# A change to a kernel

A Trainium2 kernel in raw Bass. Each change is traced through the code before it is run; then its result is given, and at the end why.

## The inputs

From the reference program:

~~~python
D_MODEL = 1024
BATCH = 1
SEQ = 512
DEPTH = 1
D_POOL = D_MODEL // 2
POOL_WINDOWS = (2, 4, 8, 16)
N_POOL_GROUPS = len(POOL_WINDOWS)
POOL_GROUP_DIM = D_POOL // N_POOL_GROUPS
V_HEAD_DIM = 64
N_HEADS = (D_MODEL // 2) // V_HEAD_DIM
D_ATTN = N_HEADS * V_HEAD_DIM
D_MIX = D_POOL + D_ATTN
QK_NOPE_DIM = 64
QK_ROPE_DIM = 32
QK_DIM = QK_NOPE_DIM + QK_ROPE_DIM
Q_LORA_RANK = D_MODEL // 4
KV_LORA_RANK = D_MODEL // 8
ROPE_THETA = 10000.0
Q_BLOCK = 128
D_IN_PROJ = D_POOL + Q_LORA_RANK + KV_LORA_RANK + QK_ROPE_DIM
N_EXPERTS = 32
TOP_K = 4
D_EXPERT = D_MODEL
SWIGLU_ALPHA = 1.702
SWIGLU_LIMIT = 7.0
MOE_BLOCK = 128
RMS_EPS = 1e-6
H_A = 4
DK_A = 128
DV_A = 128
W_A = H_A * DV_A
CONV_W = 4
CHUNK = 64
H_B = 4
R_KV = 128
DV_B = 128
W_B = H_B * DV_B
H_IDX = 8
D_IDX = 64
TOPK_MAX = 256
N_BUCKETS = 32
MAX_EXACT = 16
MAX_DIST = 128
EPS = 1e-6
SPLITS = (3 * W_A, W_A, H_A, H_A, H_B * R_KV, R_KV, W_B, H_IDX * D_IDX, D_IDX, H_IDX)
D_IN = 3792
def setup_inputs(seed=0):
    out = dict(first_inputs(seed))
    for name, value in second_inputs(seed + 1).items():
        if name != "x":
            out[name + "_2"] = value
    return out
def setup_inputs(seed=0):
    import zlib
    import numpy as np
    out = dict(_drawn_inputs(seed))
    spreads = {}
    factors = {'b_gate_up': 8.0,
     'b_down': 8.0,
     'b_ada_2': 4.433,
     'g_gdn_2': 14.35,
     'g_kv_2': 8.0,
     'rel_bias_2': 2.917,
     'g_post_2': 3.882}
    for name, (base, spread) in spreads.items():
        noise = np.random.default_rng([zlib.crc32(name.encode()), seed]).standard_normal(out[name].shape)
        drawn = base * np.exp(spread * noise) if base else spread * noise
        out[name] = __import__('jax').numpy.asarray(drawn.astype(out[name].dtype))
    for name, factor in factors.items():
        out[name] = (out[name] * factor).astype(out[name].dtype)
    return out
~~~

## The kernel

This version passes the check below. Parts that the changes do not touch are left out, as marked.

~~~python
import math
from contextlib import ExitStack
import numpy as np
import concourse.bass as bass
from concourse import mybir
P = 128
F32, BF16, F16 = mybir.dt.float32, mybir.dt.bfloat16, mybir.dt.float16
F32R = mybir.dt.float32r
I32, U32 = mybir.dt.int32, mybir.dt.uint32
ALU = mybir.AluOpType
ACT = mybir.ActivationFunctionType
AX = mybir.AxisListType.X
S, D = 512, 1024
T, KT = S // P, D // P
# ... lines 15 to 25 left out
SUM_BANKS = (2, 3, 1, 0, 4, 5, 6, 7)
BY_TENSOR = (10, 11, 12, 14, 15)
BY_VECTOR = tuple(n for n in range(16) if n not in BY_TENSOR)
RAW, PARTS = 4, 6
EARLY = 4
HA, HB, HI, DI = 4, 4, 8, 64
D_IN2 = 3792
# ... lines 33 to 39 stand in the diff
                  ("g_out_pool", 4), ("g_out_attn", 4), ("c", 8), ("g_pre", 8), ("b_ada", 16),
                  ("g_gdn", 1), ("g_kv2", 1), ("conv", 48)):
    VEC[_name] = _at
    _at += _n
NVEC = _at
CON = {}
_at = 0
for _name, _n in (("ident", P), ("ones", P), ("upper", P), ("strict", P), ("negmask", P), ("iota", P),
# ... lines 48 to 52 left out
def constants():
    c = np.zeros((P, NCON), np.float32)
    p = np.arange(P)
    part, free = p[:, None], p[None, :]
    def put(name, value, n):
        c[:, CON[name]:CON[name] + n] = value
    put("ident", part == free, P)
    put("ones", 1.0, P)
    put("upper", part <= free, P)
    put("strict", part < free, P)
# ... lines 63 to 73 left out
    levels = np.zeros((P, 9 * P), np.float32)
# ... lines 75 to 110 left out
def build(nc, a, out):
    with ExitStack() as ctx:
        sems, stages = {}, []
        def sig(name):
            if name not in sems:
                sems[name] = nc.alloc_semaphore(f"{name}_{len(stages)}")
            return sems[name]
# ... lines 118 to 122 left out
        ring = ctx.enter_context(nc.sbuf_tensor("ring", [P, RING], F32))
# ... lines 124 to 133 left out
        bank = [ctx.enter_context(nc.psum_tensor(f"bank{n}", [P, 512], F32)) for n in range(8)]
# ... lines 135 to 176 left out
    def link(self, ins):
        self.n += 1
        ins.then_inc(self.sem, 1)
        self.eng.wait_ge(self.sem, self.n)
def newton(nc, chain, y, v, tmp):
    chain.link(nc.vector.scalar_tensor_tensor(out=tmp, in0=v, scalar=-0.5, in1=y, op0=ALU.mult, op1=ALU.mult))
    chain.link(nc.vector.tensor_tensor(tmp, tmp, y, ALU.mult))
    return nc.vector.scalar_tensor_tensor(out=y, in0=tmp, scalar=1.5, in1=y, op0=ALU.add, op1=ALU.mult)
def first_block(nc, a, m):
    sig, bank, ring, rest, x = m["sig"], m["bank"], m["ring"], m["rest"], m["x"]
    keep = Place(rest, m["first_free"], REST)
    ident, ones = con(m, "ident", P), con(m, "ones", P)
# ... lines 189 to 246 left out
    total, place_k, extra, upto = (f[n] for n in ("total", "place_k", "extra", "upto"))
# ... lines 248 to 253 left out
    SCALE = QK ** -0.5
# ... lines 255 to 263 left out
    with nc.Block() as block:
        @block.sync
        def _(sp):
# ... lines 267 to 323 left out
        def _(pool):
# ... lines 325 to 330 left out
            for k in range(2):
                src = w_qr[:, k, :].rearrange("p (h c) -> p h c", h=H1)
                dst = w_swap[:, k, :].rearrange("p (h c) -> p h c", h=H1)
# ... lines 334 to 336 left out
            for g in range(GROUPS):
# ... lines 338 to 350 left out
                nc.gpsimd.tensor_tensor(pa, pa, uT[:, g, :], ALU.subtract).then_inc(sig("pool_diff"), 1)
# ... lines 352 to 366 left out
                chain.link(nc.gpsimd.tensor_copy(pick[r, :], con(m, "ident", P)[r, 32 * q:32 * q + 32]))
# ... lines 368 to 371 left out
        def _(act):
# ... lines 373 to 376 left out
            def rsqrt(k, y, v):
                act.wait_ge(sig("var_ready"), k + 1)
                chain.link(nc.scalar.activation(y, v, ACT.Ln))
                nc.scalar.activation(y, y, ACT.Exp, scale=-0.5).then_inc(sig("rsqrt_ready"), 1)
            rsqrt(0, ssi, ssv)
            act.wait_ge(sig("vecT_ready"), 1)
            nc.scalar.activation(silu_t, m["vecT"][:, VEC["c"]:VEC["c"] + 8], ACT.Exp, scale=-1.0).then_inc(sig("c_exp"), 1)
            for k in range(0, KT, 2):
                act.wait_ge(sig("hT_turned"), k + 1)
                nc.scalar.activation(hT[:, k, :], bank[k % 2][:], ACT.Copy, scale=col(m, "g_attn", k)).then_inc(sig("hT_ready0"), 1)
# ... lines 387 to 424 left out
            for i in range(N_ATT):
# ... lines 426 to 428 left out
                nc.scalar.activation(probs[:, i % 2, 0:keys(i)], bank[i % 2][:, 0:keys(i)], ACT.Exp,
                                     bias=rowmax[:, i:i + 1], scale=SCALE,
# ... lines 431 to 484 left out
            nc.scalar.activation(m["gates"], m["gates"], ACT.Exp).then_inc(sig("gates_exp"), 1)
        @block.tensor
        def _(pe):
            pe.wait_ge(sig("con_loaded"), 16)
            pe.wait_ge(sig("vec_loaded"), 16 * 13)
            nc.tensor.transpose(bank[7][:, 0:NVEC], vec[0:NVEC, :], ident[0:NVEC, 0:NVEC]).then_inc(sig("vec_turned"), 1)
# ... lines 491 to 682 left out
        def _(dve):
# ... lines 684 to 893 left out
def spread(ap, n):
    return ap.unsqueeze(len(ap.shape)).broadcast_to(list(ap.shape) + [n])
def repeat(ap, n):
    return ap.unsqueeze(1).broadcast_to([ap.shape[0], n] + list(ap.shape[1:]))
def load_chunk(sp, a, m, e, c, slot):
    dst = m["ring"][0:P, slot * 2048:(slot + 1) * 2048]
# ... lines 900 to 904 left out
def load_extra_chunk(sp, a, m, e, c):
    dst = m["ring"][0:P, c * 2048:(c + 1) * 2048]
    if c < 8:
        half, k = c // 4, 2 * (c % 4)
        w = a["w_gate_up"][0, e].rearrange("(k p) (g n) -> p k g n", p=P, g=2)
        dst = dst.rearrange("p (k g n) -> p k g n", k=2, g=2)
        for q in range(2):
            sp.dma_start(dst[:, q], w[:, k + q, :, half * 512:(half + 1) * 512]).then_inc(m["sig"](f"X_chunk_loaded{c}"), 16)
    else:
        k = 2 * (c - 8)
        w = a["w_down"][0, e].rearrange("(k p) n -> p k n", p=P)
        dst = dst.rearrange("p (k n) -> p k n", k=2)
# ... lines 917 to 925 left out
    V, f = nc.vector, m["f"]
# ... lines 927 to 931 left out
    chain.link(V.scalar_tensor_tensor(out=work, in0=slot, scalar=1.0, in1=repeat(con(m, "base0", E), T), op0=ALU.add, op1=ALU.add))
# ... lines 933 to 935 left out
        ins = V.tensor_tensor(by_choice[:, t], by_choice[:, t], repeat(work[:, t, :], TOPK), ALU.mult)
# ... lines 937 to 965 left out
        for n, part in enumerate(("_hi", "_lo")):
# ... lines 967 to 995 left out
def experts(nc, a, m):
    sig, bank, ring = m["sig"], m["bank"], m["ring"]
    f = m["f"]
    ident, iota = con(m, "ident", P), con(m, "iota", P)
# ... lines 1000 to 1007 left out
    def part(i, c):
# ... lines 1009 to 1015 left out
    with nc.Block() as block:
        @block.sync
        def _(sp):
# ... lines 1019 to 1056 left out
        def _(pool):
# ... lines 1058 to 1090 left out
        def _(act):
# ... lines 1092 to 1184 left out
        def _(pe):
# ... lines 1186 to 1326 left out
        def _(dve):
# ... lines 1328 to 1332 left out
            def make_lo(i, c, counts=1):
                dve.wait_ge(sig("hi_ready"), CHUNKS * i + c + 1)
                V.tensor_tensor(lo[part(i, c)], raw(c), hi[part(i, c)].bitcast(F32), ALU.subtract).then_inc(sig("lo_ready"), counts)
# ... lines 1336 to 1355 left out
            def rows_lo(n):
                for h in range(2):
                    dve.wait_ge(sig(f"xT_hi{h}"), n)
                    V.tensor_tensor(flat(xT_lo, h), bank[5 - h][:], flat(xT_hi, h).bitcast(F32), ALU.subtract).then_inc(sig(f"xT_lo{h}"), 1)
            def act_lo(h, n):
                dve.wait_ge(sig(f"actT_hi{h}"), n)
                V.tensor_tensor(flat(actT_lo, h), bank[4 + h][:], flat(actT_hi, h).bitcast(F32), ALU.subtract).then_inc(sig(f"actT_lo{h}"), 1)
# ... lines 1363 to 1459 left out
    sig, A, xn, c = m["sig"], nc.scalar, m["f"]["xn"], slice(t, t + 1)
# ... lines 1461 to 1466 left out
    sig, V, c = m["sig"], nc.vector, slice(t, t + 1)
    dve.wait_ge(sig(pre + "squares"), 2 * t + 2)
    chain.link(V.scalar_tensor_tensor(out=m["scale_at"][:, c], in0=m["square_x"][:, c], scalar=EPS, in1=m["square_xg"][:, c], op0=ALU.mult, op1=ALU.add))
    V.tensor_scalar(m["scale_at"][:, c], m["scale_at"][:, c], 1.0 / D, EPS * EPS, ALU.mult, ALU.add).then_inc(sig(pre + "scale_at"), 1)
def pool_root(nc, pool, m, pre, t):
    sig, c = m["sig"], slice(t, t + 1)
# ... lines 1473 to 1478 left out
def act_scaled(nc, act, m, pre, t):
    sig = m["sig"]
    act.wait_ge(sig(pre + "scale_xn"), t + 1)
    act.wait_ge(sig(pre + "squares"), 2 * t + 2)
    nc.scalar.activation(m["f"]["xn"][t], m["xg"][:, t, :], ACT.Copy, scale=m["scale_xn"][:, t:t + 1]).then_inc(sig(pre + "xn_ready"), 1)
def dve_scaled(nc, dve, m, pre, t):
    sig = m["sig"]
# ... lines 1486 to 1488 left out
    sig, xn = m["sig"], m["f"]["xn"]
# ... lines 1490 to 1495 left out
            ins = nc.tensor.transpose(m["bank"][SUM_BANKS[2 * t + h]][:, (k % 4) * P:(k % 4 + 1) * P], xn[t][:, k * P:(k + 1) * P], con(m, "ident", P))
# ... lines 1497 to 1500 left out
        ins = nc.scalar.activation(m["hT"][:, k, t * P:(t + 1) * P], m["bank"][SUM_BANKS[2 * t]][:, k * P:(k + 1) * P], ACT.Identity, bias=m["mod_shift"][:, k:k + 1], scale=m["mod_scale"][:, k:k + 1])
# ... lines 1502 to 1506 left out
        ins = nc.vector.tensor_scalar(m["hT"][:, k, t * P:(t + 1) * P], m["bank"][SUM_BANKS[2 * t + 1]][:, o], m["mod_scale"][:, k:k + 1], m["mod_shift"][:, k:k + 1], ALU.mult, ALU.add)
    return ins
def load_columns(sp, a, m, n):
    at = GROUPS2[n // 2] + 256 * (n % 2)
    dst = m["ring"][:, (n % 3) * 2048:(n % 3 + 1) * 2048].rearrange("p (k n) -> p k n", k=KT)
# ... lines 1512 to 1518 left out
    sig = m["sig"]
# ... lines 1520 to 1526 left out
    sig, f = m["sig"], m["f"]
# ... lines 1528 to 1541 left out
    sig, f = m["sig"], m["f"]
# ... lines 1543 to 1551 left out
def extra_act(nc, act, m, n):
    sig, bank, f = m["sig"], m["bank"], m["f"]
    xT, gate, sigm, actT, y, hot_gateT = (f[name] for name in ("xT", "gate", "sigm", "actT", "y", "hot_gateT"))
    act.sem_inc(sig("X_y_ready"), 1)
    with act.If(n > 0):
        wait_all_else(act, m)
        with act.Fori(0, n) as j:
# ... lines 1559 to 1561 left out
            for h in range(2):
                act.wait_ge(sig(f"X_gate_ready{h}"), j + 1)
                nc.scalar.activation(sigm[:, h, :], gate[:, h, :], ACT.Sigmoid, scale=ALPHA).then_inc(sig(f"X_sigm_ready{h}"), 1)
# ... lines 1565 to 1580 left out
def extra_pe(nc, pe, m, n):
    sig, bank, ring, f, ident = m["sig"], m["bank"], m["ring"], m["f"], con(m, "ident", P)
# ... lines 1583 to 1641 left out
    sig, bank, f, iota, x = m["sig"], m["bank"], m["f"], con(m, "iota", P), m["x"]
    hot, gate, sigm, up, act_, hot_gate = (f[name] for name in ("hot", "gate", "sigm", "up", "act", "hot_gate"))
    V = nc.vector
# ... lines 1645 to 1666 left out
                ins = V.tensor_scalar(hot_gate[:, t, :], hot[:, t, :], f["total"][:, t, bass.ds(e, 1)], None, ALU.mult)
# ... lines 1668 to 1673 left out
        chain = Chain(dve, sig("X_vector_own"))
# ... lines 1675 to 1686 left out
def second_block(nc, a, m, out):
    sig, bank, ring, rest, x = m["sig"], m["bank"], m["ring"], m["rest"], m["x"]
    ident, ones, upper = con(m, "ident", P), con(m, "ones", P), con(m, "upper", P)
# ... lines 1690 to 1696 left out
    LT, AT, kg, qgT, u_sb, wT = (front.take(T, HA, P) for _ in range(6))
    state = [None, LT[:, 0], LT[:, 2], LT[:, 0]]
    v_new = [u_sb[:, 0], LT[:, 1], LT[:, 3], LT[:, 1]]
    mid = Place(ring, 3 * 4096, 4 * 4096)
    hT = m["hT"]
    inverse, inverseT = mid.take(T, HA, P), mid.take(T, HA, P)
    mid = Place(ring, 3 * 4096, 4 * 4096)
    mixT = mid.take(HA, S)
    back = Place(ring, 4 * 4096, RING)
# ... lines 1706 to 1712 stand in the diff
    keep.take(4 * D + 8)
    w_small = keep.take(KT, 208)
    tables = Place(rest, keep.at - KT * 208, keep.at)
    levels, w_uv = tables.take(9, P), tables.take(HB, P)
    z_a, z_b = keep.take(HA, S), keep.take(HB, S)
    iqT = z_b
    over_rows = Place(rest, m["first_free"], m["first_free"] + 4 * D + 8)
    q_bT = over_rows.take(HB, S)
    over_rows.align()
    hT_hi = [part.rearrange("p (k n) -> p k n", k=4) for part in (m["rounded"]("hT_hi0", "rest", over_rows.at, 2048), m["rounded"]("hT_hi1", "ring", RING - 2048, 2048))]
    ikT, ckvT, ckv = keep.take(S), keep.take(S), keep.take(T, P)
    score = [None] + [keep.take((t + 1) * P) for t in range(1, T)]
    relu = keep.take(2, S)
    taps = keep.take(2, S + 4)
    square = keep.take(2, S)
# ... lines 1728 to 1731 left out
    bias = keep.take(HB, S)
    hT_lo = [part.rearrange("p (k n) -> p k n", k=4) for part in (m["rounded"]("hT_lo0", "ring", 5 * 2048, 2048), m["rounded"]("hT_lo1", "rest", hT_lo_at, 2048))]
    small = keep.take(T, 16)
    g_kv = keep.take(P)
    beta, g, gc, eg, egl, gl, bg, s1, s2, s3 = (keep.take(T, 4) for _ in range(10))
    a_log, dt_bias = keep.take(4), keep.take(4)
    w_index = keep.take(T, HI)
    ss, ssv, ssi, sst, ss2 = (keep.take(T) for _ in range(5))
    best = keep.take(8)
    half = keep.take(1)
    rowmax, rowsum, rowinv = (keep.take(16) for _ in range(3))
    qk_var, qk_scale = keep.take(T, 8), keep.take(T, 8)
    q_scale, k_scale, beta_k = qk_scale[:, :, 0:4], qk_scale[:, :, 4:8], keep.take(T, 4)
# ... lines 1745 to 1750 stand in the diff
    N_B = T * HB
    def heads(b):
        return bank[b][:].rearrange("p (h n) -> p h n", h=HA)
    OUT_BANKS = (2, 3, 6, 7)
    def tiles_before(n):
        return 2 * n if n <= 2 else 2 * n + 1
    def w_out_rows(k):
        return w_out[:, (k - 2) % KT, :]
    with nc.Block() as block:
        @block.sync
        def _(sp):
# ... lines 1762 to 1777 left out
            for h in range(HB):
                src = bass.AP(m["bias_dram"].tensor, h * (S + P), [[1, P], [1, S]])
                sp.dma_start(bias[:, h, :], src).then_inc(sig("bias_loaded"), 16)
            sp.wait_ge(sig("small_done"), 2)
            sp.wait_ge(sig("tile_done"), 5)
            sp.dma_start(levels, a["levels"].rearrange("p (n c) -> p n c", n=9)).then_inc(sig("levels_loaded"), 16)
# ... lines 1784 to 1786 left out
            sp.wait_ge(sig("chunks_ready"), T)
            sp.wait_ge(sig("qg_ready"), T)
            sp.wait_ge(sig("kv_turned"), T)
# ... lines 1790 to 1798 left out
        def _(pool):
            chain = Chain(pool, sig("D_pool_own"))
            pool.wait_ge(sig("half_ready"), 1)
            def root_of(v, y):
                return nc.gpsimd.tensor_tensor(y, v, half.broadcast_to([P, v.shape[1]]), ALU.pow)
            pool.wait_ge(sig("var_ready"), 1)
            root_of(ssv, ssi).then_inc(sig("ckv_root"), 1)
            nc.gpsimd.memset(qkvT[:, :, 0:3], 0.0)
            nc.gpsimd.memset(taps[:, 0, 0:3], 0.0)
            nc.gpsimd.memset(taps[:, 1, 0:3], 0.0).then_inc(sig("taps_zero"), 1)
            pool.wait_ge(sig("qk_var_ready"), 1)
            nc.gpsimd.tensor_tensor(qk_scale, qk_var, half.unsqueeze(2).broadcast_to([P, T, 8]), ALU.pow).then_inc(sig("qk_root"), 1)
            def step(i):
# ... lines 1812 to 1818 stand in the diff
                elif i >= 2:
                    pool.wait_ge(sig("cross_done"), i - 1 - T)
                nc.gpsimd.tensor_tensor(step_L[:, i % 2], LT[:, t], repeat(levels[:, n, :], HA), ALU.mult).then_inc(sig("step_ready"), 1)
            def sum_bias(j):
                t, h = j // HB, j % HB
                n = (t + 1) * P
                if j >= 2:
                    pool.wait_ge(sig("logits_ready"), j - 1)
                else:
                    pool.wait_ge(sig("bias_turned"), HB)
                    pool.wait_ge(sig("chosen"), 3)
                mask = negmask if t == 0 else score[t]
                nc.gpsimd.tensor_tensor(bias_sum[:, j % 2, 0:n], bias[:, h, 3 * P - t * P:3 * P - t * P + n], mask, ALU.add).then_inc(sig("bias_sum_ready"), 1)
            pool.wait_ge(sig("levels_loaded"), 16)
# ... lines 1833 to 1843 left out
            for t in range(T):
                pool.wait_ge(sig("o_var_ready"), t + 1)
                nc.gpsimd.tensor_tensor(o_scale[:, t, :], o_var[:, t, :], half.broadcast_to([P, HA]), ALU.pow).then_inc(sig("o_root"), 1)
# ... lines 1847 to 1850 left out
        def _(act):
# ... lines 1852 to 1861 left out
            for n in range(5):
# ... lines 1863 to 1869 left out
                if n < 4:
                    A.activation(iqT[:, n, :], bank[n % 2][:], ACT.Copy).then_inc(sig("tile_read"), 1)
                    if n == 3:
                        act.wait_ge(sig("bias_row_done"), 1)
                        A.activation(bias_row[:, 0:S], bank[7][0:HB, :], ACT.Copy)
                        A.activation(bias_row[:, S:S + P], bank[6][0:HB, 0:P], ACT.Copy).then_inc(sig("bias_row_ready"), 1)
                else:
                    A.activation(ikT[0:64, :], bank[0][0:64, :], ACT.Copy)
                    A.activation(ikT[64:128, :], bank[0][0:64, :], ACT.Copy).then_inc(sig("tile_read"), 1)
# ... lines 1879 to 1888 left out
            for i in range(3 * HI):
                t = 1 + i // HI
                n = (t + 1) * P
                if i == 10:
                    act.wait_ge(sig("ckv_turned"), 1)
                    A.activation(ckvT, bank[4][:], ACT.Copy).then_inc(sig("ckvT_ready"), 1)
# ... lines 1895 to 1897 left out
                A.activation(relu[:, i % 2, 0:n], bank[2 + i % 2][:, 0:n], ACT.Relu).then_inc(sig("relu_ready"), 1)
            act.wait_ge(sig("ab_ready"), 1)
            A.activation(beta, small[:, :, 8:12], ACT.Exp, scale=-1.0).then_inc(sig("b_exp"), 1)
            act.wait_ge(sig("decay_loaded"), 32)
            A.activation(a_log, a_log, ACT.Exp).then_inc(sig("a_exp"), 1)
            A.activation(s2, s2, ACT.Exp, scale=-1.0).then_inc(sig("ab_exp"), 1)
            act.wait_ge(sig("taps_zero"), 1)
            def tail_of(n):
                act.wait_ge(sig("conv_ready"), n + 1)
                act.wait_ge(sig("relu_read"), 3 * HI)
                A.activation(relu[:, n % 2, :], qkvT[:, n, :], ACT.Sigmoid).then_inc(sig("conv_sigm"), 1)
                if n < 8:
                    act.wait_ge(sig("silu_ready"), n + 1)
                    if n >= 2:
                        act.wait_ge(sig("qk_summed"), n - 1)
                    A.activation(square[:, n % 2, :], qkvT[:, n, :], ACT.Square).then_inc(sig("qk_squared"), 1)
            for n in range(12):
                act.wait_ge(sig("tile_done"), 6 + n)
                if n >= 2:
                    act.wait_ge(sig("conv_ready"), n - 1)
                A.activation(taps[:, n % 2, 3:S + 3], bank[(5 + n) % 2][:], ACT.Copy)
                A.activation(qkvT[:, n, 3:S], bank[(5 + n) % 2][:, 0:S - 3], ACT.Copy, scale=col(m, "conv", n)).then_inc(sig("tile_read"), 1)
# ... lines 1920 to 1954 stand in the diff
                A.activation(cross[:, i % 2], bank[0][:].rearrange("p (h n) -> p h n", h=HA), ACT.Copy).then_inc(sig("cross_ready"), 1)
            def exp_probs(j):
                n = (j // HB + 1) * P
                act.wait_ge(sig("rowmax_ready"), j + 1)
                if j >= 2:
                    act.wait_ge(sig("probs_turned"), j - 1)
                A.activation(probs[:, j % 2, 0:n], logits[:, j % 2, 0:n], ACT.Exp, bias=rowmax[:, j:j + 1], accum_out=rowsum[:, j:j + 1]).then_inc(sig("probs_exp"), 1)
            def copy_probsT(j):
                n = (j // HB + 1) * P
# ... lines 1964 to 1967 left out
            def copy_ob(t):
                act.wait_ge(sig("weighed"), HB * (t + 1))
                if t >= 2:
                    act.wait_ge(sig("uv_done"), t - 1)
                A.activation(ob[t % 2], heads(7), ACT.Copy).then_inc(sig("ob_ready"), 1)
            def copy_inverseT(i):
                act.wait_ge(sig("inverse_turned"), i - T + 1)
                act.wait_ge(sig("joined"), i + 1)
                A.activation(inverseT[:, i % T], heads(4 + i % 2), ACT.Copy).then_inc(sig("inverseT_step"), 1)
            act.wait_ge(sig("qg_ready"), T)
# ... lines 1978 to 1988 left out
            def copy_wT(t):
                act.wait_ge(sig("uw_done"), t + 1)
                A.activation(wT[:, t], heads(6 + t % 2), ACT.Copy).then_inc(sig("wT_ready"), 1)
# ... lines 1992 to 2004 left out
            for t in range(T):
                for c in range(2):
                    act.wait_ge(sig("mix_done"), 2 * t + c + 1)
                    A.activation(square[:, c, :], bank[OUT_BANKS[2 * (t % 2) + c]][:], ACT.Square, accum_out=(ss, ss2)[c][:, t:t + 1]).then_inc(sig("mix_squared"), 1)
                    act.wait_ge(sig("mix_squared"), 2 * t + c + 1)
        @block.tensor
        def _(pe):
            M = nc.tensor
            def tile(i, w, c0, n):
                if i >= 2:
                    pe.wait_ge(sig("tile_read"), i - 1)
# ... lines 2016 to 2018 left out
            def split_tile(n, c):
                i = 2 * n + 1 + c
                pe.wait_ge(sig("w_lo_ready"), n - 1)
                pe.wait_ge(sig("hT_lo_ready"), 2)
                pe.wait_ge(sig("tile_read"), i - 1)
                o = slice(c * P, (c + 1) * P)
                for k in range(KT):
                    for w, h in ((w_hi[n % 2], hT_hi), (w_lo[n % 3], hT_hi), (w_hi[n % 2], hT_lo)):
                        ins = M.matmul(bank[i % 2][:], w[:, k, o], h[k // 4][:, k % 4, :], start=(k == 0 and h is hT_hi and w is w_hi[n % 2]), stop=(k == KT - 1 and h is hT_lo))
                ins.then_inc(sig("tile_done"), 1)
# ... lines 2029 to 2034 left out
            M.matmul(bank[6][0:HB, 0:P], rel_bias, bucket_rows[:, S:S + P], start=True, stop=True).then_inc(sig("bias_row_done"), 1)
# ... lines 2036 to 2038 left out
            for t in range(T):
                o = bank[6 + t // 3][:, (t % 3) * 144:(t % 3) * 144 + 144]
                for k in range(KT):
                    ins = M.matmul(o, hT[:, k, t * P:(t + 1) * P], w_small[:, k, DI:208], start=(k == 0), stop=(k == KT - 1), skip_group_check=True)
                if t >= 2:
                    ins.then_inc(sig("small_done"), 1)
            pe.wait_ge(sig("tile_read"), 5)
            for i in range(3 * HI):
                t, h = 1 + i // HI, i % HI
                r = slice(64 * (h % 2), 64 * (h % 2) + 64)
                if i >= 2:
                    pe.wait_ge(sig("relu_ready"), i - 1)
                if i == 10:
                    pe.wait_ge(sig("ckv_ready"), 1)
                    for q in range(T):
                        ins = M.transpose(bank[4][:, q * P:(q + 1) * P], ckv[:, q, :], ident)
                    ins.then_inc(sig("ckv_turned"), 1)
                M.matmul(bank[2 + i % 2][:, 0:(t + 1) * P], iqT[r, h // 2, t * P:(t + 1) * P], ikT[r, 0:(t + 1) * P], start=True, stop=True).then_inc(sig("index_done"), 1)
            pe.wait_ge(sig("small_ready"), 1)
            def qk_sum(n):
                pe.wait_ge(sig("qk_squared"), n + 1)
                for t in range(T):
                    at = 8 * t + n
                    ins = M.matmul(bank[7][:, at:at + 1], square[:, n % 2, t * P:(t + 1) * P], ones[:, 0:1], start=True, stop=True, skip_group_check=True)
                ins.then_inc(sig("qk_summed"), 1)
            for n in range(12):
# ... lines 2065 to 2125 stand in the diff
                if t >= 2:
                    pe.wait_ge(sig("inverse_step"), t - 1)
                for h in range(HA):
                    ins = M.transpose(bank[2 + t % 2][:, h * P:(h + 1) * P], step_L[:, t % 2, h, :], ident)
                ins.then_inc(sig("joined"), 1)
            def turn_inverse(i):
                pe.wait_ge(sig("inverse_step"), i + 1)
                pe.wait_ge(sig("inverseT_step"), i - 1)
                for h in range(HA):
                    ins = M.transpose(bank[4 + i % 2][:, h * P:(h + 1) * P], inverse[:, i % T, h, :], ident)
                ins.then_inc(sig("inverse_turned"), 1)
            def cross_of(i):
# ... lines 2138 to 2142 left out
                for h in range(HA):
                    ins = M.matmul(bank[0][:, h * P:(h + 1) * P], step_L[:, i % 2, h, :], inverse[:, t, h, :], start=True, stop=True, skip_group_check=True)
                ins.then_inc(sig("cross_done"), 1)
            def b_logits(j):
                t, h = j // HB, j % HB
                if j:
                    pe.wait_ge(sig("logits_ready"), j)
                if j >= HB + 3:
                    pe.wait_ge(sig("b_gated"), (j - 3) // HB)
                M.matmul(bank[1][:, 0:(t + 1) * P], q_bT[:, h, t * P:(t + 1) * P], ckvT[:, 0:(t + 1) * P], start=True, stop=True).then_inc(sig("b_logits_done"), 1)
# ... lines 2153 to 2173 left out
            pe.wait_ge(sig("ckvT_ready"), 1)
# ... lines 2175 to 2284 left out
        def _(dve):
            chain = Chain(dve, sig("D_vector_own"))
            V = nc.vector
            def variance(v, s, scale):
                V.tensor_scalar(v, s, scale, EPS, ALU.mult, ALU.add).then_inc(sig("var_ready"), 1)
            def make_lo(n):
                dve.wait_ge(sig("w_hi_ready"), n - 1)
                V.tensor_tensor(w_lo[n % 3], halves[n % 3], w_hi[n % 2].bitcast(F32), ALU.subtract).then_inc(sig("w_lo_ready"), 1)
            V.memset(half, -0.5).then_inc(sig("half_ready"), 1)
            for n in range(2):
                dve.wait_ge(sig("hT_hi_ready"), n + 1)
                V.tensor_tensor(hT_lo[n], hT[:, 4 * n:4 * n + 4, :], hT_hi[n].bitcast(F32), ALU.subtract).then_inc(sig("hT_lo_ready"), 1)
# ... lines 2297 to 2302 left out
            for i in range(3 * HI):
                t, h = 1 + i // HI, i % HI
                n = (t + 1) * P
                if i == 6:
# ... lines 2307 to 2311 left out
                    ins.then_inc(sig("ckv_ready"), 1)
                dve.wait_ge(sig("relu_ready"), i + 1)
                if h == 0:
                    V.tensor_scalar(score[t], relu[:, i % 2, 0:n], w_index[:, t, 0:1], None, ALU.mult).then_inc(sig("relu_read"), 1)
                else:
                    dve.wait_ge(sig("relu_read"), i)
                    V.scalar_tensor_tensor(out=score[t], in0=relu[:, i % 2, 0:n], scalar=w_index[:, t, h:h + 1], in1=score[t], op0=ALU.mult, op1=ALU.add).then_inc(sig("relu_read"), 1)
# ... lines 2319 to 2343 left out
            V.tensor_scalar(g, g, -1.0, None, ALU.mult).then_inc(sig("g_ready"), 1)
            GONE = -3.0e38
            def choose(i):
                t, r = 1 + i // 16, i % 16
                chain.link(V.max(best, score[t]))
                chain.link(V.match_replace(score[t], best, score[t], GONE))
                if r == 15:
                    V.tensor_scalar(score[t], score[t], -2.0e38, NEG, ALU.is_gt, ALU.mult).then_inc(sig("chosen"), 1)
            rounds = iter(range(48))
            for n in range(12):
                dve.wait_ge(sig("tile_read"), 6 + n)
                dve.wait_ge(sig("taps_zero"), 1)
                w = [col(m, "conv", 12 * j + n) for j in range(CONV)]
                for j in range(1, CONV):
                    ins = V.scalar_tensor_tensor(out=qkvT[:, n, :], in0=taps[:, n % 2, j:j + S], scalar=w[j], in1=qkvT[:, n, :], op0=ALU.mult, op1=ALU.add)
                    if j < CONV - 1:
                        chain.link(ins)
                ins.then_inc(sig("conv_ready"), 1)
                if n % 2:
                    make_lo(4 + n // 2)
# ... lines 2364 to 2386 stand in the diff
                    ins = V.scalar_tensor_tensor(out=dst, in0=dst, scalar=col(m, "g_gdn"), in1=square[:, n % 2, :], op0=ALU.mult, op1=ALU.mult)
# ... lines 2388 to 2436 stand in the diff
                V.tensor_tensor(inverseT[:, t], one, step_L[:, t % 2], ALU.subtract).then_inc(sig("inverseT_step"), 1)
                dve.wait_ge(sig("joined"), t + 1)
                V.tensor_tensor(inverse[:, t], one, heads(2 + t % 2), ALU.subtract).then_inc(sig("inverse_step"), 1)
            def step(i):
                n, t = i // T, i % T
                dve.wait_ge(sig("joined"), i + 1)
                if n < 6:
                    dve.wait_ge(sig("inverse_step"), i - T + 1)
                    V.tensor_tensor(inverse[:, t], inverse[:, t], heads(2 + i % 2), ALU.subtract).then_inc(sig("inverse_step"), 1)
                else:
                    V.tensor_tensor(inverseT[:, t], inverseT[:, t], heads(4 + i % 2), ALU.subtract).then_inc(sig("inverseT_last"), 1)
            def logits_of(j):
                n = (j // HB + 1) * P
# ... lines 2450 to 2462 left out
            def gate_b(t):
                dve.wait_ge(sig("uv_done"), t + 1)
                dve.wait_ge(sig("z_ready"), 8)
                gated = z_b[:, :, t * P:(t + 1) * P]
                V.tensor_tensor(gated, heads(1), gated, ALU.mult).then_inc(sig("b_gated"), 1)
# ... lines 2468 to 2477 left out
            def copy_u(t):
                dve.wait_ge(sig("uw_done"), t + 1)
                V.tensor_copy(u_sb[:, t], heads(2 + t % 2)).then_inc(sig("u_ready"), 1)
            def delta_values(t):
                dve.wait_ge(sig("u_ready"), t + 1)
                dve.wait_ge(sig("ws_done"), t)
                V.tensor_tensor(v_new[t], u_sb[:, t], heads(0), ALU.subtract).then_inc(sig("v_new_ready"), 1)
# ... lines 2485 to 2493 left out
            def gate_o(t):
                dve.wait_ge(sig("o_squared"), t + 1)
                V.tensor_tensor(mixT[:, :, t * P:(t + 1) * P], heads(4), z_a[:, :, t * P:(t + 1) * P], ALU.mult).then_inc(sig("o_gated"), 1)
            def variance_o(t):
                dve.wait_ge(sig("o_summed"), t + 1)
                V.tensor_scalar(o_var[:, t, :], bank[5][:, 0:HA], 1.0 / P, EPS, ALU.mult, ALU.add).then_inc(sig("o_var_ready"), 1)
            def norm_o(t):
# ... lines 2501 to 2503 left out
                V.tensor_tensor(normed, normed, heads(5), ALU.mult).then_inc(sig("mixT_a"), 1)
# ... lines 2505 to 2522 left out
            for t in range(T):
# ... lines 2524 to 2528 left out
                for c in range(2):
                    o = slice(c * 512, (c + 1) * 512)
                    part = (inv, tmp)[c]
# ... lines 2532 to 2537 left out
    sig, bank = m["sig"], m["bank"]
# ... lines 2539 to 2559 left out
def kernel(**inputs):
# ... lines 2561 to 2566 left out
    table, levels, onehot = constants()
# ... lines 2568 to 2574 left out
~~~

## The check

Each version is built for the chip and then run in the instruction-level simulator with its race detector on. The run must end, and the outputs must be finite and agree with the reference within bounds. A version can fail by a data race, a semaphore race, a deadlock, NaN or inf, wrong values, a read of memory that it has not written, or a refusal by the build. The simulator fills memory that was never written with NaN and refuses most reads of bytes that still belong to an earlier tile.

## Change 1, to the kernel above

~~~diff
--- before.py
+++ after.py
@@ -33,7 +33,7 @@
 CONV = 4
 KEEP = 128
 BUCKETS = 32
-GROUPS2 = (3208, 0, 512, 1024, 2056, 1536, 2696)
+GROUPS2 = (3208, 0, 512, 1024, 1536, 2696, 2056)
 VEC = {}
 _at = 0
 for _name, _n in (("g_attn", 8), ("b_pool", 4), ("pool_scale", 4), ("g_q", 2), ("g_kv", 1),
@@ -1706,7 +1706,6 @@
     qkvT = back.take(12, S)
     back = Place(ring, 4 * 4096 + 12 * S, RING)
     step_L, cross = back.take(2, HA, P), back.take(2, HA, P)
-    diff, decay_row = step_L, cross
     back = Place(ring, 4 * 4096, RING)
     w_out = back.take(KT, D)
     keep = Place(rest, m["first_free"], REST)
@@ -1745,6 +1744,7 @@
     before_z = z_a.rearrange("p h n -> p (h n)")
     bucket_rows, rel_bias, bias_row = before_z[0:BUCKETS, 0:S + P], before_z[0:BUCKETS, S + P:S + P + HB], before_z[0:HB, D:D + S + P]
     bias_sum, logits, probs = relu, taps[:, :, 0:S], square
+    diff, decay_row = (part.rearrange("p a (h n) -> p a h n", h=HA) for part in (relu, taps[:, :, 0:S]))
     ob = [part.rearrange("p (h n) -> p h n", h=HB) for part in (var, inv)]
     o_square, o_var, o_scale = taps[:, :, 0:S], s1, s2
     SCALE_B = P ** -0.5
@@ -1812,7 +1812,6 @@
                 n, t = i // T, i % T
                 if n == 0:
                     pool.wait_ge(sig("chunks_ready"), t + 1)
-                    pool.wait_ge(sig("qg_ready"), T)
                 if 2 <= i < T + 2:
                     pool.wait_ge(sig("joined"), i - 1)
                     pool.wait_ge(sig("inverseT_step"), i - 1)
@@ -1920,35 +1919,56 @@
                 if n % 2:
                     make_hi(4 + n // 2)
                 tail_of(n)
+            def exp_diff(t):
+                act.wait_ge(sig("diff_ready"), t + 1)
+                chain.link(A.activation(diff[:, t % 2], diff[:, t % 2], ACT.Exp))
+                act.wait_ge(sig("scales_ready"), 1)
+                for h in range(HA):
+                    ins = A.activation(diff[:, t % 2, h, :], diff[:, t % 2, h, :], ACT.Copy, scale=k_scale[:, t, h:h + 1])
+                ins.then_inc(sig("decay_ready"), 1)
+            def exp_rows(t):
+                if t >= 2:
+                    act.wait_ge(sig("qg_ready"), t - 1)
+                A.activation(decay_row[:, t % 2], heads(2 + 2 * (t % 2)), ACT.Exp).then_inc(sig("decay_row_ready"), 1)
             for n in range(12):
                 i = 17 + n
                 act.wait_ge(sig("tile_done"), i + 1)
-                dst = (q_bT, z_a, z_b)[n // 4][:, n % 4, :]
-                if n == 4:
+                dst = (z_a, z_b, q_bT)[n // 4][:, n % 4, :]
+                if n == 0:
                     act.wait_ge(sig("bias_stored"), 16)
                 A.activation(dst, bank[i % 2][:], ACT.Copy).then_inc(sig("tile_read"), 1)
                 if n % 2 and 10 + n // 2 < 2 * len(GROUPS2):
                     make_hi(10 + n // 2)
-                if n >= 4:
-                    j = n - 4
-                    if j >= 2:
-                        act.wait_ge(sig("z_ready"), j - 1)
+                if n < 8:
+                    if n >= 2:
+                        act.wait_ge(sig("z_ready"), n - 1)
                     act.wait_ge(sig("tile_read"), i + 1)
                     act.wait_ge(sig("qk_summed"), 8)
-                    A.activation(square[:, j % 2, :], dst, ACT.Sigmoid).then_inc(sig("z_sigm"), 1)
-            for h in range(HB):
-                act.wait_ge(sig("bias_done"), h + 1)
-                A.activation(bias[:, h, :], bank[4 + h % 2][:], ACT.Copy).then_inc(sig("bias_turned"), 1)
-            for t in range(T):
-                act.wait_ge(sig("diff_ready"), t + 1)
-                if t >= 2:
-                    act.wait_ge(sig("qg_ready"), t - 1)
-                A.activation(decay_row[:, t % 2], bank[0 + 4 * (t % 2)][:].rearrange("p (h n) -> p h n", h=HA), ACT.Exp).then_inc(sig("decay_row_ready"), 1)
-                A.activation(diff[:, t % 2], diff[:, t % 2], ACT.Exp).then_inc(sig("decay_ready"), 1)
-                A.activation(egl[:, t, :], egl[:, t, :], ACT.Exp).then_inc(sig("egl_ready"), 1)
-                if t == 0:
+                    A.activation(square[:, n % 2, :], dst, ACT.Sigmoid).then_inc(sig("z_sigm"), 1)
+                if n == 8:
                     act.wait_ge(sig("gc_ready"), 1)
-                    A.activation(eg, gc, ACT.Exp).then_inc(sig("eg_ready"), 1)
+                    A.activation(eg, gc, ACT.Exp)
+                    A.activation(gl, gl, ACT.Exp)
+                    A.activation(egl, egl, ACT.Exp).then_inc(sig("eg_ready"), 1)
+                if n == 9:
+                    for h in range(HB):
+                        act.wait_ge(sig("bias_done"), h + 1)
+                        A.activation(bias[:, h, :], bank[4 + h % 2][:], ACT.Copy).then_inc(sig("bias_turned"), 1)
+                if n >= 10:
+                    exp_diff(n - 10)
+                    exp_rows(n - 10)
+            def scale_k(t):
+                act.wait_ge(sig("kv_turned"), t + 1)
+                act.wait_ge(sig("kv_scales"), 1)
+                for h in range(HA):
+                    A.activation(wT[:, t, h, :], heads(6)[:, h, :], ACT.Copy, scale=bg[:, t, h:h + 1])
+                    ins = A.activation(kg[:, t, h, :], heads(6)[:, h, :], ACT.Copy, scale=egl[:, t, h:h + 1])
+                ins.then_inc(sig("kg_ready"), 1)
+            for t in range(T):
+                if t + 2 < T:
+                    exp_diff(t + 2)
+                    exp_rows(t + 2)
+                scale_k(t)
             def copy_cross(i):
                 act.wait_ge(sig("cross_done"), i + 1 - T)
                 act.wait_ge(sig("joined"), i - 1)
@@ -2065,61 +2085,79 @@
                 split_tile(2 + n // 2, n % 2)
                 if 1 <= n <= 8:
                     qk_sum(n - 1)
-            for n in range(12):
-                split_tile(8 + n // 2, n % 2)
-                if n == 3:
-                    pe.wait_ge(sig("scales_ready"), 1)
-                    pe.wait_ge(sig("relu_ready"), 3 * HI)
-                    for t in range(T):
-                        for h in range(HA):
-                            ins = M.matmul(bank[2 + t][:, h * P:(h + 1) * P], q_scale[:, t, h:h + 1].broadcast_to([P, P]), ident, start=True, stop=True, skip_group_check=True)
-                        ins.then_inc(sig("q_rows"), 1)
-            pe.wait_ge(sig("levels_loaded"), 16)
-            pe.wait_ge(sig("bias_loaded"), 64)
-            pe.wait_ge(sig("ckvT_ready"), 1)
-            for h in range(HB):
-                if h >= 2:
-                    pe.wait_ge(sig("bias_turned"), h - 1)
-                else:
-                    pe.wait_ge(sig("q_scaled"), T)
-                M.matmul(bank[4 + h % 2][:], levels[:, 7, :], bias[:, h, :], start=True, stop=True).then_inc(sig("bias_done"), 1)
-            pe.wait_ge(sig("g_ready"), 1)
-            for t in range(T):
-                ins = M.matmul(bank[6][:, 4 * t:4 * t + 4], upper, g[:, t, :], start=True, stop=True, skip_group_check=True)
-            ins.then_inc(sig("gc_done"), 1)
-            pe.wait_ge(sig("tile_read"), 29)
-            pe.wait_ge(sig("q_scaled"), T)
-            pe.wait_ge(sig("relu_ready"), 3 * HI)
-            pe.wait_ge(sig("bias_turned"), HB)
-            pe.wait_ge(sig("silu_ready"), 12)
-            pe.wait_ge(sig("gc_ready"), 1)
-            def chunk_products(t):
-                b0, b1 = 4 * (t % 2), 4 * (t % 2) + 1
-                c = slice(t * P, (t + 1) * P)
-                if t >= 1:
-                    pe.wait_ge(sig("chunks_ready"), t)
-                    pe.wait_ge(sig("kv_chunk_ready"), t)
+            def sum_g():
+                pe.wait_ge(sig("g_ready"), 1)
+                pe.wait_ge(sig("ckv_ready"), 1)
+                for t in range(T):
+                    M.matmul(bank[6][:, 4 * t:4 * t + 4], upper, g[:, t, :], start=True, stop=True, skip_group_check=True)
+                M.matmul(bank[6][:, 16:32], ones, g.rearrange("p t h -> p (t h)"), start=True, stop=True, skip_group_check=True).then_inc(sig("gc_done"), 1)
+            def rows_of_q():
+                pe.wait_ge(sig("scales_ready"), 1)
+                pe.wait_ge(sig("relu_ready"), 3 * HI)
+                for t in range(T):
+                    for h in range(HA):
+                        ins = M.matmul(bank[2 + t][:, h * P:(h + 1) * P], q_scale[:, t, h:h + 1].broadcast_to([P, P]), ident, start=True, stop=True, skip_group_check=True)
+                    ins.then_inc(sig("q_rows"), 1)
+            def turn_bias():
+                pe.wait_ge(sig("levels_loaded"), 16)
+                pe.wait_ge(sig("bias_loaded"), 64)
+                pe.wait_ge(sig("ckvT_ready"), 1)
+                pe.wait_ge(sig("q_scaled"), T)
+                for h in range(HB):
+                    if h >= 2:
+                        pe.wait_ge(sig("bias_turned"), h - 1)
+                    M.matmul(bank[4 + h % 2][:], levels[:, 7, :], bias[:, h, :], start=True, stop=True).then_inc(sig("bias_done"), 1)
+            def chunk_rows(t):
+                b0 = 2 + 2 * (t % 2)
+                if t == 1:
+                    pe.wait_ge(sig("bias_turned"), HB)
                 if t >= 2:
                     pe.wait_ge(sig("decay_row_ready"), t - 1)
+                    pe.wait_ge(sig("LT_ready"), t - 1)
                 for h in range(HA):
                     o = slice(h * P, (h + 1) * P)
                     M.matmul(bank[b0][:, o], g[:, t, h:h + 1].broadcast_to([P, P]), upper, start=True, stop=True, skip_group_check=True)
-                    ins = M.matmul(bank[b1][:, o], beta_k[:, t, h:h + 1].broadcast_to([P, P]), ident, start=True, stop=True, skip_group_check=True)
+                    ins = M.matmul(bank[b0 + 1][:, o], beta_k[:, t, h:h + 1].broadcast_to([P, P]), ident, start=True, stop=True, skip_group_check=True)
                 ins.then_inc(sig("rows_done"), 1)
+            def chunk_scores(t):
+                c = slice(t * P, (t + 1) * P)
+                if t:
+                    pe.wait_ge(sig("chunks_ready"), t)
                 for h in range(HA):
                     o = slice(h * P, (h + 1) * P)
-                    M.matmul(bank[2][:, o], qkvT[:, 4 + h, c], qkvT[:, 4 + h, c], start=True, stop=True, skip_group_check=True)
-                    ins = M.matmul(bank[3][:, o], qkvT[:, 4 + h, c], qkvT[:, h, c], start=True, stop=True, skip_group_check=True)
+                    M.matmul(bank[0][:, o], qkvT[:, 4 + h, c], qkvT[:, 4 + h, c], start=True, stop=True, skip_group_check=True)
+                    ins = M.matmul(bank[1][:, o], qkvT[:, 4 + h, c], qkvT[:, h, c], start=True, stop=True, skip_group_check=True)
                 ins.then_inc(sig("kk_done"), 1)
+            def turn_kv(t):
+                c = slice(t * P, (t + 1) * P)
+                if t:
+                    pe.wait_ge(sig("kg_ready"), t)
+                    pe.wait_ge(sig("beta_v_ready"), t)
                 for h in range(HA):
                     o = slice(h * P, (h + 1) * P)
                     M.transpose(bank[6][:, o], qkvT[:, 4 + h, c], ident)
                     ins = M.transpose(bank[7][:, o], qkvT[:, 8 + h, c], ident)
                 ins.then_inc(sig("kv_turned"), 1)
-            for t in range(T):
-                chunk_products(t)
+            for n in range(12):
+                split_tile(8 + n // 2, n % 2)
+                if n == 3:
+                    rows_of_q()
+                    sum_g()
+                if n == 8:
+                    turn_bias()
+                if n in (9, 10):
+                    chunk_rows(n - 9)
+            pe.wait_ge(sig("tile_read"), 29)
+            pe.wait_ge(sig("silu_ready"), 12)
+            pe.wait_ge(sig("gc_ready"), 1)
+            for t in range(T):
+                chunk_scores(t)
+                turn_kv(t)
+                if t + 2 < T:
+                    chunk_rows(t + 2)
             pe.wait_ge(sig("chunks_ready"), T)
-            pe.wait_ge(sig("kv_chunk_ready"), T)
+            pe.wait_ge(sig("kg_ready"), T)
+            pe.wait_ge(sig("beta_v_ready"), T)
             pe.wait_ge(sig("decay_row_ready"), T)
             for t in range(T):
                 pe.wait_ge(sig("step_ready"), t + 1)
@@ -2364,23 +2402,23 @@
                 choose(next(rounds))
                 dve.wait_ge(sig("conv_sigm"), n + 1)
                 V.tensor_tensor(qkvT[:, n, :], qkvT[:, n, :], relu[:, n % 2, :], ALU.mult).then_inc(sig("silu_ready"), 1)
-                if n % 2 == 0:
-                    choose(next(rounds))
                 if n == 8:
                     dve.wait_ge(sig("qk_summed"), 8)
                     V.tensor_scalar(qk_var, bank[7][:, 0:32].rearrange("p (t n) -> p t n", t=T), EPS, None, ALU.add).then_inc(sig("qk_var_ready"), 1)
             dve.wait_ge(sig("qk_root"), 1)
             V.tensor_scalar(q_scale, q_scale, P ** -0.5, None, ALU.mult)
             V.tensor_tensor(beta_k, beta, k_scale, ALU.mult).then_inc(sig("scales_ready"), 1)
-            for n in range(10, 12):
-                for _ in range(4):
-                    choose(next(rounds))
-                make_lo(n)
-            for _ in range(4):
-                choose(next(rounds))
+            def diff_of(t):
+                dve.wait_ge(sig("rows_done"), t + 1)
+                for h in range(HA):
+                    ins = V.scalar_tensor_tensor(out=diff[:, t % 2, h, :], in0=heads(2 + 2 * (t % 2))[:, h, :], scalar=gc[:, t, h:h + 1], in1=levels[:, 8, :], op0=ALU.subtract, op1=ALU.min)
+                ins.then_inc(sig("diff_ready"), 1)
+            def scale_v(t):
+                dve.wait_ge(sig("kv_turned"), t + 1)
+                V.tensor_tensor(u_sb[:, t], heads(7), spread(beta[:, t, :], P), ALU.mult).then_inc(sig("beta_v_ready"), 1)
             for n in range(8):
                 dst = (z_a, z_b)[n // 4][:, n % 4, :]
-                for _ in range(3 if n < 2 else 2):
+                for _ in range(2 + n % 2):
                     choose(next(rounds))
                 dve.wait_ge(sig("z_sigm"), n + 1)
                 if n < 4:
@@ -2388,49 +2426,45 @@
                 else:
                     ins = V.tensor_tensor(dst, dst, square[:, n % 2, :], ALU.mult)
                 ins.then_inc(sig("z_ready"), 1)
-                if n in (1, 3):
-                    make_lo(12 + n // 2)
-                if n < T:
-                    dve.wait_ge(sig("q_rows"), n + 1)
+                if n % 2:
+                    make_lo(10 + n // 2)
+                if n >= 4:
+                    dve.wait_ge(sig("q_rows"), n - 3)
                     dve.wait_ge(sig("silu_ready"), 4)
-                    q = qkvT[:, 0:4, n * P:(n + 1) * P]
-                    V.tensor_tensor(q, q, heads(2 + n), ALU.mult).then_inc(sig("q_scaled"), 1)
+                    q = qkvT[:, 0:4, (n - 4) * P:(n - 3) * P]
+                    V.tensor_tensor(q, q, heads(n - 2), ALU.mult).then_inc(sig("q_scaled"), 1)
             dve.wait_ge(sig("gc_done"), 1)
             dve.wait_ge(sig("levels_loaded"), 16)
-            V.tensor_copy(gc, bank[6][:, 0:16].rearrange("p (t h) -> p t h", t=T)).then_inc(sig("gc_ready"), 1)
-            dve.wait_ge(sig("gc_ready"), 1)
-            for t in range(T):
-                b0, b1 = 4 * (t % 2), 4 * (t % 2) + 1
-                dve.wait_ge(sig("rows_done"), t + 1)
-                if t >= 2:
-                    dve.wait_ge(sig("chunks_ready"), t - 1)
-                last = bank[b0][:].rearrange("p (h n) -> p h n", h=HA)[:, :, P - 1]
-                V.tensor_tensor(egl[:, t, :], last, gc[:, t, :], ALU.subtract)
-                for h in range(HA):
-                    ins = V.scalar_tensor_tensor(out=diff[:, t % 2, h, :], in0=bank[b0][:, h * P:(h + 1) * P], scalar=gc[:, t, h:h + 1], in1=levels[:, 8, :], op0=ALU.subtract, op1=ALU.min)
-                ins.then_inc(sig("diff_ready"), 1)
-                if t == 0:
-                    dve.wait_ge(sig("eg_ready"), 1)
-                    dve.wait_ge(sig("scales_ready"), 1)
-                    chain.link(V.tensor_tensor(bg, beta_k, eg, ALU.mult))
+            total = bank[6][:, 16:32].rearrange("p (t h) -> p t h", t=T)
+            chain.link(V.tensor_copy(gc, bank[6][:, 0:16].rearrange("p (t h) -> p t h", t=T)))
+            V.tensor_copy(gl, total)
+            V.tensor_tensor(egl, total, gc, ALU.subtract).then_inc(sig("gc_ready"), 1)
+            for _ in range(4):
+                choose(next(rounds))
+            dve.wait_ge(sig("eg_ready"), 1)
+            V.tensor_tensor(bg, beta_k, eg, ALU.mult)
+            V.tensor_tensor(egl, egl, k_scale, ALU.mult).then_inc(sig("kv_scales"), 1)
+            for _ in range(6):
+                choose(next(rounds))
+            diff_of(0)
+            for _ in range(4):
+                choose(next(rounds))
+            diff_of(1)
+            for _ in range(2):
+                choose(next(rounds))
+            for t in range(T):
+                b1 = 3 + 2 * (t % 2)
                 dve.wait_ge(sig("kk_done"), t + 1)
                 dve.wait_ge(sig("decay_ready"), t + 1)
-                for h in range(HA):
-                    ins = V.scalar_tensor_tensor(out=LT[:, t, h, :], in0=heads(2)[:, h, :], scalar=k_scale[:, t, h:h + 1], in1=diff[:, t % 2, h, :], op0=ALU.mult, op1=ALU.mult)
-                chain.link(ins)
-                chain.link(V.tensor_tensor(LT[:, t], LT[:, t], heads(b1), ALU.mult))
-                for h in range(HA):
-                    ins = V.scalar_tensor_tensor(out=AT[:, t, h, :], in0=heads(3)[:, h, :], scalar=k_scale[:, t, h:h + 1], in1=diff[:, t % 2, h, :], op0=ALU.mult, op1=ALU.mult)
-                ins.then_inc(sig("chunks_ready"), 1)
+                chain.link(V.tensor_tensor(LT[:, t], heads(0), diff[:, t % 2], ALU.mult))
+                V.tensor_tensor(LT[:, t], LT[:, t], heads(b1), ALU.mult).then_inc(sig("LT_ready"), 1)
+                V.tensor_tensor(AT[:, t], heads(1), diff[:, t % 2], ALU.mult).then_inc(sig("chunks_ready"), 1)
                 dve.wait_ge(sig("decay_row_ready"), t + 1)
-                V.tensor_copy(gl[:, t, :], decay_row[:, t % 2, :, P - 1])
                 V.tensor_tensor(qgT[:, t], qkvT[:, 0:4, t * P:(t + 1) * P], decay_row[:, t % 2], ALU.mult).then_inc(sig("qg_ready"), 1)
-                dve.wait_ge(sig("kv_turned"), t + 1)
-                dve.wait_ge(sig("egl_ready"), t + 1)
-                chain.link(V.tensor_tensor(egl[:, t, :], egl[:, t, :], k_scale[:, t, :], ALU.mult))
-                V.tensor_tensor(kg[:, t], heads(6), spread(egl[:, t, :], P), ALU.mult)
-                V.tensor_tensor(u_sb[:, t], heads(7), spread(beta[:, t, :], P), ALU.mult)
-                V.tensor_tensor(wT[:, t], heads(6), spread(bg[:, t, :], P), ALU.mult).then_inc(sig("kv_chunk_ready"), 1)
+                scale_v(t)
+                if t + 2 < T:
+                    dve.wait_ge(sig("chunks_ready"), t + 1)
+                    diff_of(t + 2)
             for t in range(T):
                 one = repeat(ident, HA)
                 dve.wait_ge(sig("step_ready"), t + 1)
~~~

### Trace

Step 1. Hunks in order.
- `GROUPS2`: last three entries become 1536, 2696, 2056.
- `diff, decay_row` leave `step_L, cross` (ring) for views of `relu` and `taps[:, :, 0:S]`.
- Pool `step`: the wait on `qg_ready` T goes.
- Activation: new `exp_diff`, `exp_rows`, `scale_k`; destinations become z_a, z_b, q_bT; the `bias_turned` copies (banks 4, 5) move inside the loop at n == 9; the exps of gc and egl move to n == 8, with a new one of gl.
- PE: `sum_g`, `rows_of_q`, `turn_bias`, `chunk_rows`, `chunk_scores`, `turn_kv`; the first three and two `chunk_rows` run between split tiles. Banks 0 to 7; semaphores `gc_done`, `q_rows`, `bias_done`, `rows_done`, `kk_done`, `kv_turned`, `kg_ready`, `beta_v_ready`, `LT_ready`.
- Vector: `choose` calls respread, `make_lo(10..13)` placed in the z loop, `q_scaled` moved to n = 4..7, a new gc/gl/egl section, new chunk loop.

Step 2. Column order. D_IN2 splits: qkv 0..1536, z_a 1536..2048, two groups of 4 up to 2056, q_b 2056..2568, R_KV to 2696, z_b 2696..3208, index after it. New groups 4, 5, 6 are 1536, 2696, 2056, and `dst = (z_a, z_b, q_bT)[n // 4]` matches them. The values agree.

Step 3. Overwriting z_a and z_b sooner. z_a shares bytes with `bias_row`; the wait `bias_stored` 16 moved to n == 0 with the first z_a write. z_b is iqT, now written at n = 4. The iqT readers are the `index_done` matmuls, which PE issues before the split tiles; matmuls complete in program order by the Trainium skill's TensorE page, and `tile_done` is awaited. Closed.

Step 4. Aliases of diff and decay_row. `relu[:, n % 2, :]` is last read by Vector for `silu_ready`, and diff is written later on that queue, behind the `chain.link` waits of the `choose` calls in between. taps is read by the conv instructions; `tail_of` has waited on `conv_ready` 12 before `exp_rows(0)`. bias_sum is also relu: pool writes it after `bias_turned` 4 and `chosen` 3, neither of which covers diff for t = 2, 3. The order of pool's `step` and `sum_bias` calls is left out; if `step(3)` precedes, its `chunks_ready` 4 covers it. This stays open.

Step 5. step_L without the `qg_ready` wait. step_L no longer holds diff. Its first write waits `chunks_ready` 1, hence `kk_done` 1, which PE issues after `tile_read` 29. Every split tile is then finished, so any hT or weight bytes underneath are dead.

Step 6. Round count. Conv loop 12 (the six extra calls removed); z loop `range(2 + n % 2)` over 8 trips = 20; then 4 + 6 + 4 + 2 = 16. The total is 48, equal to `iter(range(48))`.

Step 7. Low parts of the weights. PE trip n = 4 uses half 10, needing `w_lo_ready` 9, from `make_lo(10)` at Vector z trip 1. That trip waits `z_sigm` 2, which needs tiles n = 0 and 1 only. `make_lo(11)` is at trip 3 for PE n = 6, 12 at trip 5 for n = 8, 13 at trip 7 for n = 10. Activation makes `make_hi(10 + n // 2)` at n = 1, 3, 5, 7. Every supply precedes its need by at least two tiles.

Step 8. PE at n == 3. `rows_of_q` waits `scales_ready` 1, which Vector gives before its z loop, and `relu_ready` 24, already past. `sum_g` waits `g_ready` and `ckv_ready`, both earlier on Vector. The first 16 columns of bank 6 plus 16:32 are disjoint column groups with start and stop in one matmul each. Vector reads them after `gc_done`. Nothing blocks here.

Step 9. Vector up to gc. `q_scaled` at z trips 4..7 waits `q_rows` 1..4, available from PE n == 3. Trip 7 needs `z_sigm` 8, so tile n = 7. `gc_ready` follows; Activation at n == 8 waits `gc_ready` 1 after `tile_done` 26. No instruction here needs a tile above 8.

Step 10. `turn_bias` at PE n == 8. Split tile first: half 8 + 4 = 12, c = 0, i = 2*12 + 1 = 25, raising `tile_done` to 26. Then `turn_bias()` waits `levels_loaded`, `bias_loaded`, `ckvT_ready` and `q_scaled` 4, all reachable by step 9. h = 0 writes bank 4, h = 1 writes bank 5, `bias_done` = 2. h = 2: `pe.wait_ge(sig("bias_turned"), h - 1)` needs 1.

Who gives the first `bias_turned`? In the printed code it is the Activation block under `if n == 9`. That trip begins with i = 17 + 9 = 26 and `act.wait_ge(sig("tile_done"), i + 1)`, that is 27.

Step 11. Who gives `tile_done` 27? PE trip n = 9: half 12, c = 1, i = 26. It stands after `turn_bias()` in PE's program order. So PE sits at h = 2 waiting for `bias_turned` 1, with `tile_done` at 26, while Activation sits at the top of n = 9 waiting for `tile_done` 27, with `bias_turned` at 0.

Could the counts be off by one? Tile i = 4 (ikT) precedes; conv trip n waits 6 + n and reads bank (5 + n) % 2, so tile i gives count i + 1. The trip n = 8 wait is 26 and is met by tile 25. The count is exact. HB = 4, so h = 2 does exist. The old code put both sides after all twelve tiles and had no such crossing. The wait is a sequencer wait on an in-order stream, and the TensorE reorder window only pulls LDWEIGHTS ahead, so tile 26 cannot overtake it.

Step 12. Does another engine break the circle? Vector passes gc, issues its choices, then stops at `rows_done` 1, which PE gives after trip 9. Pool's `sum_bias` needs `bias_turned` 4. SP stops at `chunks_ready`. None of them increments `tile_done` or `bias_turned` in printed code.

Step 13. Remaining places. `chunk_rows(0)` writes banks 2 and 3, freed by `q_scaled` 4; `chunk_rows(1)` writes 4 and 5 after `bias_turned` 4. `LT_ready` and `decay_row_ready` guard t = 2, 3, and the diff read of the same bank precedes LT on Vector. `scale_k` reads bank 6 after `kv_turned` and `kv_scales`; `turn_kv` waits `kg_ready` and `beta_v_ready` before refilling 6 and 7. These look sound but would be reached only past the circle.

Step 14. Weighing. The circle between PE at `turn_bias` h = 2 and Activation at n = 9 is certain on every schedule and precedes all chunk work. The open bias_sum question of step 4 lies behind it. The forecast is a hang, with PE waiting for `bias_turned` 1 and Activation for `tile_done` 27.

Verdict before the run: it deadlocks (chance of passing: 3 in 100).

### Result

The version deadlocked.

~~~text
DeadlockException: Deadlock detected!
simulate(): machine quiescent with 34 timeline(s) still parked — deadlock:
  core 0 I-4470: parked on SemWait { wait: SyncWait { sync_type: semaphore, id: 102, ant_name: Some("chunks_ready_2"), wait_mode: sem_ge_imm, wait_value: Some(4), wait_reg: None }, receive_overhead_ns: 0 }
  core 0 I-4501: parked on SemWait { wait: SyncWait { sync_type: semaphore, id: 102, ant_name: Some("chunks_ready_2"), wait_mode: sem_ge_imm, wait_value: Some(1), wait_reg: None }, receive_overhead_ns: 35 }
  core 0 I-4916: parked on SemWait { wait: SyncWait { sync_type: semaphore, id: 134, ant_name: Some("tile_done_2"), wait_mode: sem_ge_imm, wait_value: Some(27), wait_reg: None }, receive_overhead_ns: 8 }
[cut]
~~~

## Trying a fix

Steps 10 and 11 found it: I-4916, on `tile_done` 27, is Activation at n == 9, while PE waits inside `turn_bias`. The `chunks_ready` 4 and 1 waits lie behind. PE must supply tile 26 before `turn_bias`, beside its n == 9 partner.

~~~diff
--- before.py
+++ after.py
@@ -2144,5 +2144,5 @@
                     rows_of_q()
                     sum_g()
-                if n == 8:
+                if n == 9:
                     turn_bias()
                 if n in (9, 10):
~~~

PE now raises `tile_done` to 27 before `turn_bias`, so Activation reaches its four copies and h = 2 gets `bias_turned` 1. `chunk_rows(0)` still follows, and `chunk_rows(1)` waits for `bias_turned` 4, already on its way. No count changes. Recounting the chunk waits shows no second circle. The remaining risk is a hidden race, chiefly `bias_sum` over `diff`, where pool's call order is left out. Chance of passing: 80 in 100.

The patched version passed the check.

The printed messages show Activation's half of the circle; PE's half follows from the code. The pass, with only the `turn_bias` call moved, bears out the circle that steps 10 and 11 traced, and the check found no second fault behind it; the patched version was not run on a chip. The patch cures the fault with no added wait or count. It gives up one trip of the bias product's early start: all four matmuls now follow tile 26. Leaving h = 0 and 1 at n == 8 and moving only h = 2 and 3 would also break the circle, untested.

## Why change 1 failed

The deciding rule is the code's own: a circle of waits on in-order streams cannot end, whichever stream is slower. The Trainium skill's TensorE page lets only LDWEIGHTS be pulled ahead of matmuls in flight, so a chip would hang too (not run). Before the change, PE issued the bias matmuls and Activation made its copies only after all twelve tiles, so neither side owed the other a tile.

The trace in hindsight. The forecast of a hang was right, and steps 10 and 11 decided it. Of step 12's other stops, SP's fits the parked wait on `chunks_ready` 4. The parked wait on 1 fits Pool's `step(0)`, a stop that step 12 did not name: it named only the `bias_turned` 4 that `sum_bias` needs. Neither engine feeds the circle, so the step's conclusion holds. The 48 rounds of step 6 recount as 12 + 20 + 16.

Step 4 left the order of Pool's `step` and `sum_bias` calls open because those lines are left out. The patched version keeps the same `relu` aliases, and its pass shows that the checker found no race there, no more. Steps 7 and 13 likewise describe waits that the patched version keeps.

To carry over. When a producer and consumer pair is moved inside loops that two engines walk in step, compare the trip on each side: a wait in one engine's stream must not need an increment that the other engine gives only after it has waited for something that the first engine does later in its own stream, here the tile of trip n + 1.
